# A change to a kernel

A Trainium2 kernel in Tile. Each change is traced through the code before it is run; then its result is given, and at the end why.

## The inputs

From the reference program:

~~~python
D_MODEL = 1024
BATCH = 1
SEQ = 256
DEPTH = 1
N_HEADS_A = 8
HEAD_DIM = 64
WIDTH_A = N_HEADS_A * HEAD_DIM
IDX_HEADS = 8
IDX_DIM = 64
TOPK_MAX = 256
N_HEADS_B = 8
WIDTH_B = N_HEADS_B * HEAD_DIM
N_BUCKETS = 32
MAX_DISTANCE = 128
PEER_HEADS = 8
N_KEYS = 128
N_EXPERTS = N_KEYS * N_KEYS
PEER_QDIM = 256
PEER_HALF = PEER_QDIM // 2
PEER_TOPK = 16
Q_BLOCK = 128
TOK_CHUNK = 128
EPS = 1e-6
IN_SPLIT_SIZES = (WIDTH_A, WIDTH_A, WIDTH_A,
                  IDX_HEADS * IDX_DIM, IDX_DIM, IDX_HEADS,
                  WIDTH_B, WIDTH_B, WIDTH_B,
                  D_MODEL, D_MODEL)
IN_WIDTH = 3 * WIDTH_A + IDX_HEADS * IDX_DIM + IDX_DIM + IDX_HEADS + 3 * WIDTH_B + 2 * D_MODEL
MEM_LEN = 256
CONV_CH = D_MODEL // 4
MOBA_WIDTH = D_MODEL // 2
N_MOBA_HEADS = MOBA_WIDTH // HEAD_DIM
GLA_WIDTH = D_MODEL // 4
N_GLA_HEADS = 4
GLA_DV = GLA_WIDTH // N_GLA_HEADS
GLA_DK = GLA_DV // 2
GLA_KEY_WIDTH = N_GLA_HEADS * GLA_DK
GLA_GATE_RANK = 16
GLA_CHUNK = 64
def setup_inputs(seed=0):
    out = dict(first_inputs(seed))
    for name, value in second_inputs(seed + 1).items():
        if name != "x":
            out[name + "_2"] = value
    return out
def setup_inputs(seed=0):
    import zlib
    import numpy as np
    out = dict(_drawn_inputs(seed))
    spreads = {}
    factors = {'b_ada': 3.869,
     'norm1_g': 3.13,
     'norm2_g': 2.907,
     'sc_conv_b_2': 6.102,
     'gla_b_gate_2': 8.0,
     'gla_norm_g_2': 4.015,
     'norm_xattn_g_2': 8.0,
     'norm_mem_g_2': 7.302,
     'ffn_conv_b_2': 23.552,
     'norm_ffn_g_2': 8.0}
    for name, (base, spread) in spreads.items():
        noise = np.random.default_rng([zlib.crc32(name.encode()), seed]).standard_normal(out[name].shape)
        drawn = base * np.exp(spread * noise) if base else spread * noise
        out[name] = __import__('jax').numpy.asarray(drawn.astype(out[name].dtype))
    for name, factor in factors.items():
        out[name] = (out[name] * factor).astype(out[name].dtype)
    return out
~~~

## The kernel

This version passes the check below. Parts that the changes do not touch are left out, as marked.

~~~python
import math
from contextlib import ExitStack
import numpy as np
import concourse.bass as bass
import concourse.tile as tile
from concourse import mybir
FT = mybir.dt.float32
FR = mybir.dt.float32r
BF = mybir.dt.bfloat16
U32 = mybir.dt.uint32
AF = mybir.ActivationFunctionType
OP = mybir.AluOpType
AX = mybir.AxisListType
PSUM = bass.MemoryType.PSUM
DRAM = bass.MemoryType.DRAM
T = 256
D = 1024
KT = 8
# ... lines 19 to 26 stand in the diff
ROUTE_PER = (1, 1, 2)
class Scratch:
    def __init__(self, flat):
        self.flat, self.at, self.names = flat, 0, {}
    def tile(self, shape, dtype, name=None, tag=None, bufs=1):
        key = (name, tuple(shape))
        views = self.names.setdefault(key, [])
        if len(views) < bufs:
            n = int(np.prod(shape[1:]))
            v = self.flat[:shape[0], self.at:self.at + n]
            self.at += n
            assert self.at <= self.flat.shape[1]
            if len(shape) == 3:
                v = v.rearrange("p (a b) -> p a b", b=shape[2])
            elif len(shape) == 4:
                v = v.rearrange("p (a b c) -> p a b c", b=shape[2], c=shape[3])
            views.append(v if dtype == FT else v.bitcast(dtype))
        else:
            views.append(views.pop(0))
        return views[-1]
class Turns:
    def __init__(self, scratch, turns):
        self.scratch, self.turns = scratch, turns
    def tile(self, shape, dtype, name=None, tag=None, bufs=None):
        return self.scratch.tile(shape, dtype, name="w_" + name, bufs=bufs or self.turns)
class Net:
    def __init__(self, ctx, tc, ap, dbg=None):
        self.ctx = ctx
        self.tc, self.nc, self.ap, self.dbg = tc, tc.nc, ap, dbg or (lambda *a: None)
        self.const = ctx.enter_context(tc.tile_pool(name="const", bufs=1))
        self.raw = ctx.enter_context(tc.tile_pool(name="raw", bufs=4))
        self.split_p = ctx.enter_context(tc.tile_pool(name="split", bufs=3))
        self.psp = ctx.enter_context(tc.tile_pool(name="ps", bufs=2, space=PSUM))
        self.hnp = ctx.enter_context(tc.tile_pool(name="hnp", bufs=1, side="right"))
        self.dram = ctx.enter_context(tc.tile_pool(name="dram", bufs=1, space=DRAM))
    def ps(self, shape, tag="mm"):
        return self.psp.tile(shape, FT, name="ps_" + tag, tag=tag, bufs={"acc": 4, "mm": 2, "sm": 2}[tag])
    def weights(self, src, eng="v", hl=None, behind=None):
        nc = self.nc
        raw = self.raw.tile([128, 1024], FT, name="wraw")
        nc.sync.dma_start(raw, src)
        h, l = hl or [self.split_p.tile([128, 1024], FR, name=n) for n in ("wh", "wl")]
        nc.scalar.activation(h, raw, AF.Copy)
        with self.tc.issue_after(behind.ins) if behind else ExitStack():
            (nc.vector if eng == "v" else nc.gpsimd).tensor_tensor(l, raw, h.bitcast(FT), op=OP.subtract)
        return h, l
    def hi_lo(self, name):
        return [self.hnp.tile([128, KT, T], FR, name=f"{name}{i}", tag=f"hn{i}") for i in range(2)]
    def split(self, h, l, src, chunk=512):
# ... lines 76 to 79 left out
        if len(src.shape) == 3:
            step = max(1, chunk // src.shape[2])
            for i in range(0, src.shape[1], step):
                s = slice(i, i + step)
                nc.scalar.activation(h[:, s], src[:, s], AF.Copy)
                nc.vector.tensor_tensor(l[:, s], src[:, s], h[:, s].bitcast(FT), op=OP.subtract)
        else:
            self.last_high = nc.scalar.activation(h, src, AF.Copy)
            nc.vector.tensor_tensor(l, src, h.bitcast(FT), op=OP.subtract)
    def split_scaled(self, h, l, src, g):
        nc = self.nc
        nc.scalar.activation(h, src, AF.Copy, scale=g)
        self.last_low = nc.vector.scalar_tensor_tensor(l, src, g, h.bitcast(FT), op0=OP.mult, op1=OP.subtract)
    def mm3(self, out, a, b, first, last, **kw):
        mm = self.nc.tensor.matmul
        mm(out, a[0], b[0], start=first, stop=False, **kw)
        mm(out, a[0], b[1], start=False, stop=False, **kw)
        self.last_mm = mm(out, a[1], b[0], start=False, stop=last, **kw)
    def fm_block(self, w, x, kts=KT, off=0, out=None):
        ps = self.ps([128, T]) if out is None else out
        for k in range(kts):
            o = off + k * 128
            self.mm3(ps, (w[0][:, o:o + 128], w[1][:, o:o + 128]), (x[0][:, k, :], x[1][:, k, :]),
                     k == 0, k == kts - 1)
        return ps
    def tm_block(self, src, x, ncol, engs, consume):
        per = 1024 // ncol
        ps = [self.ps([128, ncol], "acc") for _ in range(2)]
        for c in range(KT // per):
            w = self.weights(src[c], engs[c % 2])
            for i in range(per):
                k = c * per + i
                for tb in range(2):
                    t = slice(tb * 128, tb * 128 + 128)
                    self.mm3(ps[tb], (x[0][:, k, t], x[1][:, k, t]),
                             (w[0][:, i * ncol:(i + 1) * ncol], w[1][:, i * ncol:(i + 1) * ncol]),
                             k == 0, k == KT - 1)
        for tb in range(2):
            consume(tb, ps[tb])
# ... lines 119 to 141 left out
        ps = self.ps([128, 2], "sm")
        for tb in range(2):
# ... lines 144 to 156 left out
        ps = self.ps([128, 2, 128], "sm")
        for tb in range(2):
# ... lines 159 to 167 left out
    def constants(self):
# ... lines 169 to 173 left out
        self.ident = c.tile([128, 128], FT, name="ident")
        nc.vector.tensor_scalar(self.ident, diag, 0.0, None, op0=OP.is_equal)
# ... lines 176 to 180 left out
        self.vecs = c.tile([128, 7, 8], FT, name="vecs")
        self.b_ada = c.tile([128, 48], FT, name="b_ada")
        self.mod = c.tile([128, 48], FT, name="mod")
        self.gs = c.tile([128, 2, 8], FT, name="gs")
    def load_cond(self, pool):
        nc = self.nc
        row = pool.tile([1, D], FT, name="crow")
        nc.sync.dma_start(row, self.ap["c"])
        self.cond = pool.tile([128, D], FT, name="cond")
        for z in range(2):
            cs = slice(512 * z, 512 * z + 512)
            ps = self.ps([128, 512], "mm")
            nc.tensor.matmul(ps, self.ones[0:1, :], row[:, cs], start=True, stop=True)
            self.last_act = nc.scalar.activation(self.cond[:, cs], ps, AF.Silu)
        self.condd = self.dram.tile([1, D], FT, name="condd")
        nc.scalar.dma_start(self.condd, self.cond[0:1, :])
    def ada_one(self, pool, j, w=None):
        nc = self.nc
        if w is None:
            w = self.raw.tile([128, D], FT, name="wraw")
        nc.sync.dma_start(w, self.ap["w_ada"][j])
        junk = pool.tile([128, D], FT, name="junk")
        self.last_ada = nc.vector.scalar_tensor_tensor(junk, w, 1.0, self.cond, op0=OP.mult, op1=OP.mult,
                                                       accum_out=self.mod[:, j:j + 1])
    def ada_end(self, j0, j1):
        self.nc.vector.tensor_add(self.mod[:, j0:j1], self.mod[:, j0:j1], self.b_ada[:, j0:j1])
    def adaln(self, pool, y, r):
        nc = self.nc
        hl = self.hi_lo("hn2")
        for k in range(KT):
            z = pool.tile([128, T], FT, name="hn", tag="yt", bufs=2)
            nc.vector.tensor_mul(z, y[:, k], r)
            shift = self.mod[:, 24 + k:25 + k]
            nc.scalar.activation(hl[0][:, k], z, AF.Identity, bias=shift)
            nc.vector.scalar_tensor_tensor(hl[1][:, k], z, shift, hl[0][:, k].bitcast(FT), op0=OP.add, op1=OP.subtract)
        return hl
    def first_mixer(self):
        nc, tc, ap = self.nc, self.tc, self.ap
        with ExitStack() as es:
            x1 = es.enter_context(tc.tile_pool(name="x1", bufs=1, side="right"))
            x = self.x = x1.tile([128, KT, T], FT, name="x")
            P = es.enter_context(tc.tile_pool(name="m1", bufs=1))
            A = es.enter_context(tc.tile_pool(name="m1a", bufs=1))
            self.cm = P.tile([128, 256], FT, name="cm")
            nc.vector.tensor_scalar(self.cm, self.relx, 0.0, NEG, op0=OP.is_gt, op1=OP.mult)
# ... lines 226 to 229 left out
            self.load_cond(A)
            sq = P.tile([128, KT, T], FT, name="sqs", tag="bias1")
            for k in range(0, KT, 2):
# ... lines 233 to 235 left out
                    pair = nc.vector.tensor_add(sq[:, k - 2:k], sq[:, k - 2:k], sq[:, k:k + 2])
            nc.scalar.dma_start(self.vecs, self.ap["vecs"])
            nc.scalar.dma_start(self.b_ada, self.ap["b_ada"])
            self.table = self.exp_ln_table(self.last_act)
            ps = self.ps([128, T], "sm")
            for i, k in enumerate((0, 1, 4, 5)):
                nc.tensor.matmul(ps, self.ones, sq[:, k], start=i == 0, stop=i == 3)
# ... lines 243 to 338 stand in the diff
                nc.tensor.transpose(ps[:, tb], wiT[64:72, tb * 128:tb * 128 + 128], self.ident[64:72, 64:72])
            nc.vector.tensor_copy(wi, ps)
            with tc.issue_after(qi_last.ins):
                bk = P.tile([32, 384], FT, name="bk")
                nc.scalar.dma_start(bk, ap["bucket"])
                rb = P.tile([32, 8], FT, name="rb")
                nc.scalar.dma_start(rb, ap["rel_bias"])
                ps = self.ps([128, 384], "sm")
# ... lines 347 to 350 left out
                nc.scalar.dma_start(line, rr)
                rows = self.dram.tile([128, 8 * 384], FT, name="rows")[:, :]
                nc.scalar.dma_start(rows, bass.AP(tensor=line.tensor, offset=line.offset, ap=[[0, 128], [1, 8 * 384]]))
                bias = []
                for tb in range(2):
                    n = 128 * (tb + 1)
                    b = P.tile([128, 8, n], FT, name=f"bias{tb}")
# ... lines 358 to 368 stand in the diff
                    rv = rel[:, :nh * n].rearrange("p (a b) -> p a b", b=n)
                    nc.scalar.activation(rv, ps, AF.Relu)
                    for i in range(nh):
# ... lines 372 to 416 stand in the diff
            while todo:
                behind()
            self.ada_end(16, 40)
            mg = self.hi_lo("mg")
            for j2 in range(4):
                wa = self.weights(ap["w_proj"][2 * j2], "g")
                wb = self.weights(ap["w_proj"][2 * j2 + 1])
                for i in range(2):
                    j = 2 * j2 + i
                    pa = self.fm_block(wa, ya, 4, i * 512)
                    m = W.tile([128, T], FT, name="m")
                    nc.vector.tensor_mul(m, pa, sg[0][:, j])
                    pb = self.fm_block(wb, yb, 4, i * 512)
                    m2 = W.tile([128, T], FT, name="m2")
                    nc.vector.tensor_mul(m2, pb, sg[1][:, j])
# ... lines 432 to 434 left out
            gs = self.gs[:, 1]
            nc.vector.scalar_tensor_tensor(gs, self.mod[:, 32:40], 1.0, self.vecs[:, 1], op0=OP.add, op1=OP.mult)
            y2 = P.tile([128, KT, T], FT, name="y2", tag="sga")
            for j in range(8):
                ps = self.fm_block(self.weights(ap["w_out"][j]), mg)
                nc.vector.scalar_tensor_tensor(x[:, j], ps, self.mod[:, 16 + j:17 + j], x[:, j],
                                               op0=OP.mult, op1=OP.add)
                self.squares(P, tot, x, j)
                nc.vector.tensor_scalar(y2[:, j], x[:, j], gs[:, j:j + 1], None, op0=OP.mult)
            self.dbg("x_mix1", x)
            self.xd = self.dram.tile([128, KT, T], FT, name="xd")
            nc.scalar.dma_start(self.xd, x)
# ... lines 447 to 453 stand in the diff
            for i in range(per):
# ... lines 455 to 464 stand in the diff
        sts = [P.tile([128, 3, H], FT, name=f"st{tb}") for tb in range(2)]
        def group(tb, h0, ps):
            lg, st = lgs[tb], sts[tb]
            nh = ps.shape[1]
            hs = slice(h0, h0 + 2 * nh - 1, 2)
            src = logits(tb, lg, hs, ps)
            nc.vector.tensor_reduce(st[:, 0, hs], src, axis=AX.X, op=OP.max)
            nc.vector.tensor_scalar(st[:, 0, hs], st[:, 0, hs], -1.0 if scale is None else scale[:, 1, tb:tb + 1],
                                    None, op0=OP.mult)
            for i in range(nh):
                h = h0 + 2 * i
                nc.scalar.activation(lg[:, h], src[:, i], AF.Exp, bias=st[:, 0, h:h + 1],
                                     scale=1.0 if scale is None else scale[:, 0, tb:tb + 1],
                                     accum_out=st[:, 1, h:h + 1])
            nc.vector.reciprocal(st[:, 2, hs], st[:, 1, hs])
            for i in range(nh):
                h = h0 + 2 * i
                nc.vector.tensor_scalar(lg[:, h], lg[:, h], st[:, 2, h:h + 1], None, op0=OP.mult)
            if ready is None:
                todo.append((tb, hs))
            elif h0 % 2:
                todo.append((tb, slice(h0 - 1, h0 + 1)))
        for g in [slice(0, H // 2)] if ready is None else [slice(i, i + 1) for i in range(H // 2)]:
# ... lines 488 to 495 stand in the diff
            hl = range(H)[hs]
# ... lines 497 to 503 stand in the diff
                    nc.vector.tensor_copy(dst[sb][:, hs, o:o + 128], t[:, sb])
# ... lines 505 to 511 stand in the diff
        for hp in range(H // 2):
            ps = self.ps([128, T], "sm")
            for p in range(2):
                h = 2 * hp + p
# ... lines 516 to 524 stand in the diff
        for p in range(2):
            s = slice(64 * p, 64 * p + 64)
            z = self.ps([128, 384], "acc")
            nc.tensor.matmul(z[:, :256], kb[s, hp, :128], qb[s, hp], start=True, stop=True)
            self.last_mm = nc.tensor.matmul(z[:, 256:], kb[s, hp, 128:], qb[s, hp, 128:], start=True, stop=True)
            zs.append(z)
        yield
        az = W.tile([128, 2, 384], FT, name="az")
        lb = W.tile([128, 2, 384], FT, name="lb")
        l1 = W.tile([128, 2, 384], FT, name="l1")
        for p in range(2):
            nc.scalar.activation(az[:, p], zs[p], AF.Abs)
        nc.scalar.activation(az, az, AF.Exp, scale=-1.0)
        nc.scalar.activation(az, az, AF.Ln, bias=1.0)
        for p in range(2):
            nc.vector.scalar_tensor_tensor(lb[:, p], zs[p], 0.0, az[:, p], op0=OP.min, op1=OP.subtract)
# ... lines 541 to 543 left out
        up = self.upper[:, None, None, :].to_broadcast([128, 2, 2, 128])
        nc.vector.tensor_mul(diag(l1), diag(l1), up)
        yield
        pss = []
        for p in range(2):
            ps = self.ps([128, 384], "sm")
            nc.tensor.matmul(ps, self.lower, l1[:, p], start=True, stop=False, skip_group_check=True)
            self.last_mm = nc.tensor.matmul(ps[:, 128:256], self.ones, l1[:, p, 256:], start=False, stop=True,
                                            skip_group_check=True)
            pss.append(ps)
        yield
        for p in range(2):
            nc.vector.tensor_add(lb[:, p], lb[:, p], pss[p])
        self.last_stick = nc.scalar.activation(lb, lb, AF.Exp)
        nc.vector.tensor_mul(diag(lb), diag(lb), up)
        yield
        ps = self.ps([128, T], "sm")
        for p in range(2):
            s = slice(64 * p, 64 * p + 64)
            h = 2 * hp + p
            nc.tensor.matmul(ps[s], vb[:, 0, 64 * h:64 * h + 64], lb[:, p, :256], start=True, stop=False,
                             skip_group_check=True)
            self.last_mm = nc.tensor.matmul(ps[s, 128:], vb[:, 1, 64 * h:64 * h + 64], lb[:, p, 256:], start=False,
                                            stop=True, skip_group_check=True)
        yield
        self.split(yb[0][:, hp], yb[1][:, hp], ps)
    def peer(self):
        nc, tc, ap = self.nc, self.tc, self.ap
        hn = self.hn2
        P = self.ctx.enter_context(tc.tile_pool(name="p1", bufs=1))
        with ExitStack() as es:
            W = es.enter_context(tc.tile_pool(name="p1w", bufs=2))
            big = P.tile([128, 128, T], FT, name="big")
            flat = big.rearrange("p a b -> p (a b)")
            tail = Scratch(flat[:, 16384:])
# ... lines 579 to 583 left out
            ws = [self.weights(ap["peer_wq"][j], "g") for j in range(FIRST)]
            pss = [self.ps([128, T], "acc") for _ in range(FIRST)]
            for k in range(KT):
                o = slice(k * 128, k * 128 + 128)
                for ps, w in zip(pss, ws):
                    self.mm3(ps, (w[0][:, o], w[1][:, o]), (hn[0][:, k], hn[1][:, k]), k == 0, k == KT - 1)
            for j in range(16):
                ps = pss[j] if j < FIRST else self.fm_block(self.weights(ap["peer_wq"][j]), hn)
                nc.scalar.activation(q[:, j], ps, AF.Copy)
# ... lines 593 to 596 left out
            nc.gpsimd.tensor_copy(io4, io[:, :, None].to_broadcast([128, 128, 4]))
# ... lines 598 to 608 left out
            def topk(tb):
# ... lines 610 to 612 left out
                    ps = self.ps([128, 4, 128], "acc")
# ... lines 614 to 653 left out
            def gates(tb):
# ... lines 655 to 660 left out
                ps = self.ps([128, 3, 128], "sm")
                for c in range(3):
                    nc.tensor.transpose(ps[:, c], ie[:, c], self.ident)
                ts = slice(tb * 128, tb * 128 + 128)
# ... lines 665 to 695 left out
                    ps = self.ps([128, 4, 128], "sm")
# ... lines 697 to 719 left out
            acc = [self.ps([128, 2, T], "acc") for _ in range(4)]
# ... lines 721 to 725 left out
            def v_part(e, j, c, w):
                self.mm3(acc[j // 2][:, j % 2], (w[0][:, 128 * j:128 * j + 128], w[1][:, 128 * j:128 * j + 128]),
                         (c[:, 0], c[:, 1]), e == 0 and j % 2 == 0, e == 127, skip_group_check=True)
# ... lines 729 to 772 left out
    def second_mixer(self):
# ... lines 774 to 780 left out
        P = self.late
        W = Turns(P, 2)
        hl = self.h3
        wsrc = ap["w_in2"]
        nb = [0]
        ahead = []
# ... lines 787 to 790 left out
        def project(behind=None):
            w, i = load()
            ps = self.ps([128, T], ("mm", "acc", "acc")[i % 3])
            with tc.issue_after(behind.ins) if behind else ExitStack():
                return self.fm_block(w, hl, out=ps)
        for _ in range(4):
# ... lines 797 to 825 left out
        def blk(dst, rs):
            ps = ahead.pop(0) if ahead else project()
            nc.vector.tensor_mul(dst, ps[:dst.shape[0]], rs[:dst.shape[0]])
        def fm(name, n, rs):
            t = P.tile([128, n, T], FT, name=name)
            for j in range(n):
                blk(t[:, j], rs)
            return t
        def tm(name):
            t = P.tile([128, 2, 512], FT, name=name)
            self.tm_block(wsrc[nb[0]:nb[0] + 4], hl, 512, "gg",
                          lambda tb, ps: nc.scalar.activation(t[:, tb], ps, AF.Identity, scale=rc[:, tb:tb + 1]))
            nb[0] += 4
            return t
# ... lines 840 to 864 left out
        steps = self.probs(P, q, k, 8, True, [P.tile([128, 8, 128 * (tb + 1)], FT, name=f"mlg{tb}") for tb in range(2)],
# ... lines 866 to 875 left out
        for j in range(2):
# ... lines 877 to 887 left out
            pT = [next(steps) for _ in range(4 if j else 2)][-1]
# ... lines 889 to 901 left out
    def gla(self, P, W, y, lr, gq, gk):
        nc, ap = self.nc, self.ap
        L = Scratch(P.flat[:, :2 * D])
# ... lines 905 to 910 left out
        ps = self.ps([128, T], "sm")
        nc.tensor.matmul(ps, gw, lr, start=True, stop=True)
        az = P.tile([128, T], FT, name="gaz")
        b = P.tile([128, T], FT, name="gcum")
        nc.scalar.activation(az, ps, AF.Abs, bias=gb)
        nc.scalar.activation(az, az, AF.Exp, scale=-1.0)
        nc.scalar.activation(az, az, AF.Ln, bias=1.0)
        nc.vector.tensor_scalar(b, ps, gb, 0.0, op0=OP.add, op1=OP.min)
# ... lines 919 to 928 left out
        nc.scalar.activation(eb, b, AF.Exp, scale=i16)
        nc.scalar.activation(kd, b, AF.Exp, scale=-i16)
# ... lines 931 to 939 left out
        ps = self.ps([128, 2, 128], "sm")
        for tb in range(2):
# ... lines 942 to 947 left out
            ps = self.ps([128, T], "sm")
# ... lines 949 to 963 left out
        pas = [self.ps([128, 2, 64], "acc") for _ in range(4)]
# ... lines 965 to 974 left out
        po = self.ps([128, 2, 4, 64], "sm")
# ... lines 976 to 998 left out
        sg = L.tile([128, 2, 256], FT, name="gsg")
        nc.scalar.activation(sg, gvo[:, :, 256:], AF.Exp, scale=-1.0)
        nc.vector.tensor_scalar(sg, sg, 1.0, None, op0=OP.add)
# ... lines 1002 to 1007 left out
        ps = self.ps([128, 2, T], "sm")
# ... lines 1009 to 1036 left out
    def add_norm(self, x, j, ps, g, hl, tot, eng=None):
# ... lines 1038 to 1041 left out
    def xattn(self):
        nc, tc, ap = self.nc, self.tc, self.ap
        x = self.x
        P = Scratch(self.late.flat[:, 8208:16384])
        W = Turns(P, 2)
# ... lines 1047 to 1050 left out
        def ready(j):
# ... lines 1052 to 1058 left out
        *_, p = self.probs(P, q, self.mk, 4, False, [P.tile([128, 4, T], FT, name=f"xlg{tb}") for tb in range(2)],
# ... lines 1060 to 1067 left out
                ps = self.fm_block(w, y, 2, i * 256, self.ps([128, T], ("mm", "acc", "acc")[i % 3]))
                self.add_norm(x, 4 * c + i, ps, 6, *self.h5, eng=nc.gpsimd)
        self.dbg("x_xattn", x)
    def ffn(self):
# ... lines 1072 to 1074 left out
        P = Scratch(self.late.flat[:, 16384:])
        W = Turns(P, 3)
# ... lines 1077 to 1089 left out
        acc = [[self.ps([128, 512], "acc") for _ in range(2)] for _ in range(2)]
        def product(i, z, tag, behind=None):
            w = self.weights(ap["ffn_up"][2 * i + z], "vg"[z ^ (i < 2)], behind=behind)
            return self.fm_block(w, hl, out=self.ps([128, T], tag))
# ... lines 1094 to 1113 left out
        def transpose_x(tb):
            for j0 in range(0, 8, 4):
                ps = self.ps([128, 4, 128], "sm")
                for j in range(4):
                    nc.tensor.transpose(ps[:, j], x[:, j0 + j, tb * 128:tb * 128 + 128], self.ident)
                nc.scalar.activation(xt[:, tb, j0 * 128:j0 * 128 + 512], ps.rearrange("p a b -> p (a b)"), AF.Copy)
        early = [product(0, 0, "mm")]
        with tc.issue_after(self.last_mm.ins):
            sums = self.square_sum(tot)
        early.append(product(0, 1, "mm", self.last_low))
        r = self.spread(P, self.rstd(P, sums), "rstd")
        c = up(0, early)
        for i in range(1, NB - 1):
# ... lines 1127 to 1129 left out
            w = self.weights(ap["ffn_down"][i - 1])
# ... lines 1131 to 1136 left out
        two = [(i, c, self.weights(ap["ffn_down"][i], "g")) for i, c in two]
        xf = P.tile([128, 2, D], FT, name="xf")
        for tb in range(2):
            ss = W.tile([128, 4], FT, name="oss")
            for z in range(2):
                for i, c, w in two:
                    down(i, c, w, tb, z)
                cs = slice(512 * z, 512 * z + 512)
                nc.vector.tensor_add(xt[:, tb, cs], acc[tb][z], xt[:, tb, cs])
                jk = W.tile([128, 512], FT, name="ojk")
# ... lines 1147 to 1149 left out
            nc.vector.tensor_scalar(ss[:, 2:3], ss[:, 2:3], 1.0 / D, EPS, op0=OP.mult, op1=OP.add)
            self.rsqrt(W, ss[:, 3:4], ss[:, 2:3], [128, 1])
            for z in range(2):
                cs = slice(512 * z, 512 * z + 512)
                if z:
                    nc.scalar.activation(xf[:, tb, cs], xf[:, tb, cs], AF.Copy, scale=ss[:, 3:4])
# ... lines 1156 to 1165 left out
def _fm(w, cols):
    k = w.shape[0] // 128
    b = w[:, cols].reshape(k, 128, len(cols) // 128, 128)
    return b.transpose(2, 1, 0, 3).reshape(len(cols) // 128, 128, k * 128)
def _tm(w, cols):
    per = 1024 // len(cols)
    b = w[:, cols].reshape(8 // per, per, 128, len(cols))
    return b.transpose(0, 2, 1, 3).reshape(8 // per, 128, 1024)
# ... lines 1174 to 1181 left out
def prepare(inputs):
    i = {k: np.asarray(v) for k, v in inputs.items()}
    ar = np.arange
    o = {}
    o["x"] = i["x"][0].T.reshape(8, 128, 256).transpose(1, 0, 2)
    o["mem"] = i["mem_2"][0].T.reshape(8, 128, 256).transpose(1, 0, 2)
    o["c"] = i["c"]
    o["w_ada"] = i["w_ada"][0].T.reshape(48, 128, 1024)
    o["b_ada"] = _col(i["b_ada"][0])
    o["vecs"] = np.stack([_col(v) for v in (
        i["norm1_g"][0], i["norm2_g"][0], i["final_g"], i["norm_mix_g_2"][0], i["norm_xattn_g_2"][0],
        i["norm_mem_g_2"][0], i["norm_ffn_g_2"][0])], axis=1)
# ... lines 1194 to 1200 stand in the diff
    pa = _fm(i["w_proj_a"][0], ar(1024)).reshape(4, 2, 128, 512).transpose(0, 2, 1, 3)
    pb = _fm(i["w_proj_b"][0], ar(1024)).reshape(4, 2, 128, 512).transpose(0, 2, 1, 3)
    o["w_proj"] = np.stack([pa, pb], axis=1).reshape(8, 128, 1024)
    o["w_out"] = _fm(i["w_out"][0], ar(1024))
    o["peer_wq"] = _fm(i["peer_wq"][0], ar(2048))
    o["sub_keys"] = i["peer_sub_keys"][0].reshape(16, 128, 128).transpose(2, 0, 1)
    o["peer_u"] = i["peer_u"][0].reshape(128, 128, 8, 128).transpose(1, 3, 2, 0).reshape(128, 128, 1024)
    o["peer_v"] = i["peer_v"][0].reshape(128, 128, 1024).transpose(1, 0, 2)
    w = i["w_in_2"][0]
    lr = np.concatenate([ar(3072, 3088), ar(3072 - 112, 3072)])
    cv = np.concatenate([np.concatenate([ar(256 + 128 * j, 384 + 128 * j), ar(512 + 128 * j, 640 + 128 * j),
                                         ar(128 * j, 128 * j + 128)]) for j in range(2)])
    gvo = ar(768 + 1536 + 256, 768 + 1536 + 256 + 512)
    o["w_in2"] = np.concatenate([
        _fm(w, lr), _fm(w, ar(2304, 2560)), _fm(w, ar(768, 1280)), _tm(w, gvo), _fm(w, ar(1280, 1792)),
        _tm(w, ar(1792, 2304)), _fm(w, cv)])
# ... lines 1217 to 1220 left out
    o["w_out2"] = _fm(i["w_out_2"][0], ar(1024))
    o["xq"] = _fm(i["xattn_wq_2"][0], ar(256))
    wkv = i["xattn_wkv_2"][0]
    o["xkv"] = np.concatenate([_fm(wkv, ar(256)), _tm(wkv, ar(256, 512))])
    o["xo"] = _fm(i["xattn_wo_2"][0], ar(1024)).reshape(2, 4, 128, 256).transpose(0, 2, 1, 3).reshape(2, 128, 1024)
    a = np.concatenate([ar(2752), ar(2688, 2752)]).reshape(22, 1, 128)
    up = np.concatenate([a, a + 2752], 1).reshape(-1)
    o["ffn_up"] = _fm(i["ffn_w_up_2"][0], up)
# ... lines 1229 to 1233 left out
def kernel(**inputs):
    import concourse.bacc as bacc
    from concourse.bass_utils import run_bass_kernel_spmd
# ... lines 1237 to 1240 left out
    ap["out"] = nc.dram_tensor("out_0_dram", (T, D), FT, kind="ExternalOutput").ap()
    with tile.TileContext(nc) as tc, ExitStack() as ctx:
        Net(ctx, tc, ap).run()
    r = run_bass_kernel_spmd(nc, [{f"in_{k}_dram": a for k, a in arrays.items()}], core_ids=[0])
    return r.results[0]["out_0_dram"].reshape(1, T, D)
~~~

## The check

Each version is built for the chip and then run in the instruction-level simulator with its race detector on. The run must end, and the outputs must be finite and agree with the reference within bounds. A version can fail by a data race, a semaphore race, a deadlock, NaN or inf, wrong values, a read of memory that it has not written, or a refusal by the build. The simulator fills memory that was never written with NaN and refuses most reads of bytes that still belong to an earlier tile. Tile gives a tile its slot at its first write; tiles of one tag take their slots in the order in which the code first writes them, while other ready work may be reordered; a deadlock over slots is found when the kernel is built. The race detector takes semaphore waits and drains, with what follows from them, as order. Queue order serves between TensorE's matmuls and transposes, except in the row-tile case below; on another engine it does not order a compute instruction's write after an earlier compute instruction's read, whatever the distance. It also counts as data races, when nothing orders them, two engines on one PSUM bank and 32-partition quadrant, reads included; two matmuls from different row tiles of one tiling mode into one bank and quadrant; and two Pool instructions in which different Q7 cores both read or both write the same 16 partitions, the cores being counted from each operand's start partition. A wait on an engine's compute instruction covers its earlier compute instructions. Most reads of SBUF or PSUM bytes last written under another tensor's name are refused, padding included.

## Change 1, to the kernel above

~~~diff
--- before.py
+++ after.py
@@ -19,8 +19,9 @@
 EPS = 1e-6
 NEG = -3.0e38
 TAKEN = -3.4e38
-ORDER = "awawawawwawawawa"
-STICKS = "01ggg0gg1g20gg1g3g2g3gg2gg3"
+ORDER = "wawawvawavwawavwawavw"
+LOWS = "gvggvggvggvgg"
+PLAN = "ijjaaaavvvvssqksqkqksssqkssssss" + "01ggg0gg1g20gg1g3g2g3gg2gg3"
 SPLIT = 4
 FIRST = 2
 N_PRE = (33, 37, 40)
@@ -243,96 +244,137 @@
             r = P.tile([128, T], FT, name="rstd")
             n1 = Scratch(P.tile([128, 3 * T], FT, name="norm1", tag="kx"))
             ms = n1.tile([128, T], FT, name="ms")
+            rows = [Scratch(P.tile([128, 2 * D], FT, name=f"ada{i}", tag=t)) for i, t in enumerate(("sgb", "bias1"))]
+            def ada_row(k, j):
+                self.ada_one(A, j, rows[k % 2].tile([128, D], FT, name="ada", bufs=2))
             with tc.issue_after(pair.ins):
-                self.ada_one(A, 8)
+                ada_row(0, 8)
             with tc.issue_after(self.last_ada.ins):
                 mean = nc.vector.tensor_scalar(ms, ps, 1.0 / D, EPS, op0=OP.mult, op1=OP.add)
             with tc.issue_after(mean.ins):
-                self.ada_one(A, 0)
+                ada_row(0, 0)
             with tc.issue_after(self.last_ada.ins):
                 self.rsqrt(n1, r, ms, [128, T])
+            norm_exp = self.last_exp
             bg = P.tile([128, KT], FT, name="bg")
             nc.vector.scalar_tensor_tensor(bg, self.b_ada[:, 8:16], 1.0, self.vecs[:, 0], op0=OP.add, op1=OP.mult)
             xr = P.tile([128, KT, T], FT, name="xr", tag="sga")
             for k in range(0, KT, 2):
-                nc.gpsimd.tensor_tensor(xr[:, k:k + 2], x[:, k:k + 2], r[:, None, :].to_broadcast([128, 2, T]),
-                                        op=OP.mult)
+                (nc.gpsimd if k else nc.vector).tensor_tensor(
+                    xr[:, k:k + 2], x[:, k:k + 2], r[:, None, :].to_broadcast([128, 2, T]), op=OP.mult)
             hn = self.hi_lo("hn0")
             qi = P.tile([128, 4, T], FT, name="qi", tag="qx")
             ki = P.tile([128, T], FT, name="ki")
             wiT = P.tile([128, T], FT, name="wiT")
             ka = P.tile([128, 4, T], FT, name="ka", tag="kx")
+            first, parts, lows, heads = [], [], [], {}
+            known = 0
+            F = tc.tile_pool(name="m1f", bufs=1)
+            f = F.__enter__()
             spare = [P.tile([128, 2, D], FR, name=f"w0{i}", tag=t) for i, t in enumerate(("pT0", "hm1"))]
             spare = [[t[:, i] for t in spare] for i in range(2)]
             spare += [[P.tile([128, D], FR, name="w0" + t, tag=t) for t in ts]
                       for ts in (("pT1", "bias0"), ("ya0", "ya1"), ("yb0", "yb1"), ("va", "vb"))]
-            first = []
-            def first_block():
-                i = len(first)
-                w = self.weights(ap["w_in"][i], "g", spare.pop() if spare else None)
-                first.append((w, self.ps([128, T], "acc" if i < 4 else "mm" if i < 6 else "sm")))
-                for k in range(known):
-                    first_product(i, k)
-            def first_product(i, k):
-                w, ps = first[i]
+            spare += [[f.tile([128, D], FR, name=f"w0{i}{j}") for j in range(2)] for i in range(3)]
+            banks = [self.ps([128, 2, T], t) for t in ("acc", "acc", "mm", "mm", "sm")]
+            vacc = [self.ps([128, 512], "acc") for _ in range(2)]
+            nlow = iter(LOWS)
+            def product(bank, out, l, r, last):
+                if bank in heads:
+                    with tc.issue_after(heads[bank].ins):
+                        self.last_mm = nc.tensor.matmul(out, l, r, start=False, stop=last, skip_group_check=True)
+                else:
+                    heads[bank] = nc.tensor.matmul(out, l, r, start=True, stop=last, skip_group_check=True)
+            def block_part(i, k, a, b):
                 o = slice(k * 128, k * 128 + 128)
-                self.mm3(ps, (w[0][:, o], w[1][:, o]), (hn[0][:, k], hn[1][:, k]), k == 0, k == KT - 1)
-            known = 0
-            low = None
+                product(i // 2, banks[i // 2][:, i % 2], first[i][a][:, o], hn[b][:, k], a == 1 and k == KT - 1)
+            def v_part(c, a, b):
+                for k in (2 * c, 2 * c + 1):
+                    for tb in range(2):
+                        product(8 + tb, vacc[tb], hn[b][:, k, tb * 128:tb * 128 + 128],
+                                parts[c][a][:, (k % 2) * 512:(k % 2) * 512 + 512], a == 1 and k == KT - 1)
+            def flush():
+                for p in lows:
+                    p()
+                lows.clear()
             for e in ORDER:
+                if e == "a":
+                    k = known
+                    if k:
+                        ada_row(k, 8 + k)
+                        ada_row(k, k)
+                    self.ada_end(k, k + 1)
+                    nc.vector.scalar_tensor_tensor(self.gs[:, 0, k:k + 1], self.mod[:, 8 + k:9 + k],
+                                                   self.vecs[:, 0, k:k + 1], bg[:, k:k + 1], op0=OP.mult, op1=OP.add)
+                    y = P.tile([128, T], FT, name="y1", bufs=2)
+                    for t in (hn[0][:, k], y):
+                        nc.scalar.activation(t, xr[:, k], AF.Identity, scale=self.gs[:, 0, k:k + 1],
+                                             bias=self.mod[:, k:k + 1])
+                    nc.vector.tensor_tensor(hn[1][:, k], y, hn[0][:, k].bitcast(FT), op=OP.subtract)
+                    flush()
+                    for a, b in ((0, 0), (0, 1), (1, 0)):
+                        for i in range(len(first)):
+                            block_part(i, k, a, b)
+                    known += 1
+                    continue
+                c = len(parts)
+                with tc.issue_after(norm_exp.ins) if first else ExitStack():
+                    w = self.weights(ap["w_in"][len(first) if e == "w" else 9 + c], next(nlow),
+                                     spare.pop() if e == "w" else None)
                 if e == "w":
-                    first_block()
-                    continue
-                k = known
-                if k:
-                    self.ada_one(A, 8 + k)
-                    if low:
-                        low()
-                    self.ada_one(A, k)
-                self.ada_end(k, k + 1)
-                nc.vector.scalar_tensor_tensor(self.gs[:, 0, k:k + 1], self.mod[:, 8 + k:9 + k], self.vecs[:, 0, k:k + 1],
-                                               bg[:, k:k + 1], op0=OP.mult, op1=OP.add)
-                y = P.tile([128, T], FT, name="y1", bufs=2)
-                for t in (hn[0][:, k], y):
-                    nc.scalar.activation(t, xr[:, k], AF.Identity, scale=self.gs[:, 0, k:k + 1],
-                                         bias=self.mod[:, k:k + 1])
-                nc.vector.tensor_tensor(hn[1][:, k], y, hn[0][:, k].bitcast(FT), op=OP.subtract)
-                for i in range(len(first)):
-                    first_product(i, k)
-                known += 1
-            for i, (w, ps) in enumerate(first):
-                if i < 4:
-                    qi_last = nc.scalar.activation(qi[:, i], ps, AF.Copy)
-                elif i == 4:
-                    nc.scalar.activation(ki[:64], ps[:64], AF.Copy)
-                    nc.scalar.activation(ki[64:], ps[:64], AF.Copy)
-                    nc.scalar.activation(wiT[64:72], ps[64:72], AF.Copy, scale=64 ** -0.5 * 8 ** -0.5)
+                    i = len(first)
+                    first.append(w)
+                    flush()
+                    for k in range(known):
+                        block_part(i, k, 0, 0)
+                        block_part(i, k, 0, 1)
+                        lows.append(lambda i=i, k=k: block_part(i, k, 1, 0))
                 else:
-                    nc.scalar.activation(ka[:, i - 5], ps, AF.Copy)
+                    parts.append(w)
+                    flush()
+                    v_part(c, 0, 0)
+                    v_part(c, 0, 1)
+                    lows.append(lambda c=c: v_part(c, 1, 0))
+            flush()
+            F.__exit__(None, None, None)
+            for p in range(4):
+                qi_last = nc.scalar.activation((qi, ka)[p // 2][:, p % 2 * 2:p % 2 * 2 + 2], banks[p], AF.Copy)
+            ps = banks[4][:, 0]
+            nc.scalar.activation(ki[:64], ps[:64], AF.Copy)
+            nc.scalar.activation(ki[64:], ps[:64], AF.Copy)
+            nc.scalar.activation(wiT[64:72], ps[64:72], AF.Copy, scale=64 ** -0.5 * 8 ** -0.5)
+            va = P.tile([128, 2, 512], FT, name="va")
+            for tb in range(2):
+                nc.scalar.activation(va[:, tb], vacc[tb], AF.Copy)
             W = es.enter_context(tc.tile_pool(name="m1w", bufs=2))
-            wsrc = ap["w_in"]
-            nb = [8]
             todo = list(range(16, 40))
             def behind():
                 if todo:
                     self.ada_one(A, todo.pop(0))
-            def blk():
-                w = self.weights(wsrc[nb[0]], "g")
-                nb[0] += 1
-                if nb[0] > 17:
-                    behind()
-                return self.fm_block(w, hn)
-            def fm(name, n, scale=1.0):
-                t = P.tile([128, n, T], FT, name=name, tag=name[0] + "x")
-                for j in range(n):
-                    self.last_copy = nc.scalar.activation(t[:, j], blk(), AF.Copy, scale=scale)
-                return t
-            def tm(name):
-                t = P.tile([128, 2, 512], FT, name=name)
-                self.tm_block(wsrc[nb[0]:nb[0] + 4], hn, 512, "gg",
-                              lambda tb, ps: nc.scalar.activation(t[:, tb], ps, AF.Copy))
-                nb[0] += 4
-                return t
+            def blocks(j0, outs, scale=1.0, ahead=0):
+                for j, t in enumerate(outs):
+                    ps = self.fm_block(self.weights(ap["w_in"][j0 + j], "g"), hn)
+                    for _ in range(ahead):
+                        behind()
+                    yield
+                    nc.scalar.activation(t, ps, AF.Copy, scale=scale)
+                    yield
+            def chunks(j0, t):
+                pss = [self.ps([128, 512], "acc") for _ in range(2)]
+                for k in range(KT):
+                    if k % 2 == 0:
+                        w = self.weights(ap["w_in"][j0 + k // 2], "g")
+                    o = k % 2 * 512
+                    for tb in range(2):
+                        ts = slice(tb * 128, tb * 128 + 128)
+                        self.mm3(pss[tb], (hn[0][:, k, ts], hn[1][:, k, ts]), (w[0][:, o:o + 512], w[1][:, o:o + 512]),
+                                 k == 0, k == KT - 1)
+                    if k % 2:
+                        yield
+                        if k == KT - 1:
+                            for tb in range(2):
+                                nc.scalar.activation(t[:, tb], pss[tb], AF.Copy)
+                        yield
             wi = P.tile([128, 2, 8], FT, name="wi")
             ps = self.ps([128, 2, 8], "sm")
             for tb in range(2):
@@ -358,11 +400,11 @@
                     nc.scalar.dma_start(b, bass.AP(tensor=rows.tensor, offset=rows.offset + 255 - 128 * tb,
                                                    ap=[[8 * 384 - 1, 128], [384, 8], [1, n]]))
                     bias.append(b)
-            sel = []
-            for tb in range(2):
+            sel = [P.tile([128, 128 * (tb + 1)], FT, name=f"acc{tb}") for tb in range(2)]
+            def index(tb):
                 n = 128 * (tb + 1)
                 cm = self.cm[:, 256 - n:]
-                acc = P.tile([128, n], FT, name=f"acc{tb}")
+                acc = sel[tb]
                 def add(h0, ps):
                     rel = W.tile([128, 512], FT, name="rel")
                     nh = ps.shape[1]
@@ -372,45 +414,42 @@
                         h = h0 + 2 * i
                         nc.vector.scalar_tensor_tensor(acc, rv[:, i], wi[:, tb, h:h + 1], cm if h == 0 else acc,
                                                        op0=OP.mult, op1=OP.add)
-                self.scores(qi, ki, tb, n, slice(0, 4), add)
-                m8 = W.tile([128, 8], FT, name="m8")
-                for _ in range(8):
-                    nc.vector.max(out=m8, in_=acc)
-                    nc.vector.match_replace(out=acc, in_to_replace=m8, in_values=acc, imm_value=TAKEN)
-                nc.vector.tensor_scalar(acc, acc, TAKEN, -1.0e30, op0=OP.not_equal, op1=OP.mult)
-                nc.vector.tensor_add(acc, acc, cm)
-                sel.append(acc)
-            self.dbg("sel1", sel[1])
-            nc.scalar.activation(ka[:, 3], blk(), AF.Copy)
-            qa = fm("qa", 4)
-            va = tm("va")
+                def topk():
+                    m8 = W.tile([128, 8], FT, name="m8")
+                    for _ in range(8):
+                        nc.vector.max(out=m8, in_=acc)
+                        nc.vector.match_replace(out=acc, in_to_replace=m8, in_values=acc, imm_value=TAKEN)
+                    nc.vector.tensor_scalar(acc, acc, TAKEN, -1.0e30, op0=OP.not_equal, op1=OP.mult)
+                    nc.vector.tensor_add(acc, acc, cm)
+                return self.score_steps(qi, ki, tb, n, slice(0, 4), add, topk)
             def dsa(tb, lg, hs, ps):
                 d = lg[:, hs]
                 nc.vector.scalar_tensor_tensor(d, ps, 0.125, d, op0=OP.mult, op1=OP.add)
                 nc.vector.tensor_add(d, d, sel[tb][:, None, :].to_broadcast(list(ps.shape)))
                 return d
-            steps = self.probs(P, qa, ka, 8, True, bias, dsa)
-            next(steps)
-            qb = fm("qb", 4, 0.125)
-            pT = list(steps)[-1]
-            ya = [P.tile([128, 4, T], FR, name=f"ya{i}") for i in range(2)]
-            self.attend(W, ya, pT, va, 8)
-            kb = fm("kb", 4)
-            vb = tm("vb")
-            yb = [P.tile([128, 4, T], FR, name=f"yb{i}") for i in range(2)]
+            def attention():
+                pT = None
+                for pT in self.probs(P, qa, ka, 8, True, bias, dsa, fine=True):
+                    yield
+                yield from self.attend_steps(W, ya, pT, va, 8)
+            qa = P.tile([128, 4, T], FT, name="qa", tag="qx")
+            qk = P.tile([128, 2, 4, T], FT, name="qk", tag="hm1")
+            vb = P.tile([128, 2, 512], FT, name="vb")
+            ya, yb = [[P.tile([128, 4, T], FR, name=f"y{c}{i}") for i in range(2)] for c in "ab"]
             sg = [P.tile([128, 8, T], FT, name=nm) for nm in ("sga", "sgb")]
-            gates = iter([t[:, j] for t in sg for j in range(8)])
-            sticks = [self.stick(W, hp, qb, kb, vb, yb) for hp in range(4)]
-            for s in STICKS:
+            gates = blocks(29, [t[:, j] for t in sg for j in range(8)], ahead=2)
+            steps = {"i": index(0), "j": index(1), "a": blocks(13, [qa[:, j] for j in range(4)]),
+                     "q": blocks(17, [qk[:, 0, j] for j in range(4)], 0.125),
+                     "k": blocks(21, [qk[:, 1, j] for j in range(4)]), "v": chunks(25, vb), "s": attention(), "g": gates}
+            for hp in range(4):
+                steps[str(hp)] = self.stick(W, hp, qk[:, 0], qk[:, 1], vb, yb)
+            for c in PLAN:
                 with tc.issue_after(self.last_mm.ins):
-                    ps = blk() if s == "g" else next(sticks[int(s)])
-                if s == "g":
-                    nc.scalar.activation(next(gates), ps, AF.Copy)
-                else:
-                    next(sticks[int(s)], None)
+                    next(steps[c])
+                next(steps[c], None)
             mem = self.mem_prep(P)
-            for t in gates:
-                nc.scalar.activation(t, blk(), AF.Copy)
+            for _ in gates:
+                pass
             for t in sg:
                 with tc.issue_after(self.last_exp.ins), tc.issue_after(self.last_stick.ins):
                     self.last_act = nc.scalar.activation(t, t, AF.Sigmoid)
@@ -447,7 +486,7 @@
             self.table = self.exp_ln_table(self.last_act)
             self.hn2 = self.adaln(P, y2, self.spread(P, self.rstd(P, self.square_sum(tot)), "rstd"))
             self.mem_kv(P, mem)
-    def scores(self, q, k, tb, n, pairs, consume):
+    def score_steps(self, q, k, tb, n, pairs, consume, done=None):
         per = min(512 // n, pairs.stop - pairs.start)
         for g in range(pairs.start, pairs.stop, per):
             pss = [self.ps([128, per, n], "acc") for _ in range(2)]
@@ -455,10 +494,15 @@
                 for p in range(2):
                     s = slice(64 * p, 64 * p + 64)
                     kk = k[s, g + i, :n] if len(k.shape) == 3 else k[s, :n]
-                    self.nc.tensor.matmul(pss[p][:, i], q[s, g + i, tb * 128:tb * 128 + 128], kk, start=True, stop=True)
+                    self.last_mm = self.nc.tensor.matmul(pss[p][:, i], q[s, g + i, tb * 128:tb * 128 + 128], kk,
+                                                         start=True, stop=True)
+            yield
             for p in range(2):
                 consume(2 * g + p, pss[p])
-    def probs(self, P, q, k, H, causal, lgs, logits, scale=None, ready=None):
+            if done and g + per == pairs.stop:
+                done()
+            yield
+    def probs(self, P, q, k, H, causal, lgs, logits, scale=None, ready=None, fine=False):
         nc = self.nc
         dst = (P.tile([128, H, T], FT, name="pT0"), P.tile([128, H, 128 if causal else T], FT, name="pT1"))
         todo = []
@@ -488,8 +532,12 @@
             if ready is not None:
                 ready(g.start)
             for tb in range(2):
-                self.scores(q, k, tb, 128 * (tb + 1) if causal else T, g, lambda h0, ps: group(tb, h0, ps))
-        yield
+                for _ in self.score_steps(q, k, tb, 128 * (tb + 1) if causal else T, g,
+                                          lambda h0, ps: group(tb, h0, ps)):
+                    if fine:
+                        yield
+        if not fine:
+            yield
         for z, (tb, hs) in enumerate(todo):
             lg = lgs[tb]
             sbs = lg.shape[2] // 128
@@ -497,7 +545,9 @@
             t = self.ps([128, sbs, len(hl), 128], "sm" if ready is None or z % 2 == 0 else "mm")
             for sb in range(sbs):
                 for i, h in enumerate(hl):
-                    nc.tensor.transpose(t[:, sb, i], lg[:, h, sb * 128:sb * 128 + 128], self.ident)
+                    self.last_mm = nc.tensor.transpose(t[:, sb, i], lg[:, h, sb * 128:sb * 128 + 128], self.ident)
+            if fine:
+                yield
             for sb in range(sbs):
                 o = 0 if (sb == 1 and causal) else tb * 128
                 if sb and z >= SPLIT and ready is not None:
@@ -505,7 +555,10 @@
                 else:
                     nc.scalar.activation(dst[sb][:, hs, o:o + 128], t[:, sb], AF.Copy)
             yield dst
-    def attend(self, W, y, pT, v, H, scale=None):
+    def attend(self, *a):
+        for _ in self.attend_steps(*a):
+            pass
+    def attend_steps(self, W, y, pT, v, H):
         nc = self.nc
         p0, p1 = pT
         off = T - p1.shape[2]
@@ -516,9 +569,11 @@
                 s = slice(64 * p, 64 * p + 64)
                 nc.tensor.matmul(ps[s], v[:, 0, 64 * h:64 * h + 64], p0[:, h], start=True, stop=False,
                                  skip_group_check=True)
-                nc.tensor.matmul(ps[s, off:], v[:, 1, 64 * h:64 * h + 64], p1[:, h], start=False, stop=True,
-                                 skip_group_check=True)
+                self.last_mm = nc.tensor.matmul(ps[s, off:], v[:, 1, 64 * h:64 * h + 64], p1[:, h], start=False,
+                                                stop=True, skip_group_check=True)
+            yield
             self.split(y[0][:, hp], y[1][:, hp], ps)
+            yield
     def stick(self, W, hp, qb, kb, vb, yb):
         nc = self.nc
         zs = []
@@ -1194,7 +1249,7 @@
     w = i["w_in"][0]
     kiwi = np.concatenate([ar(2048, 2112), ar(2112, 2120), ar(2048, 2104)])
     o["w_in"] = np.concatenate([
-        _fm(w, ar(1536, 2048)), _fm(w, kiwi), _fm(w, ar(512, 1024)), _fm(w, ar(0, 512)), _tm(w, ar(1024, 1536)),
+        _fm(w, ar(1536, 2048)), _fm(w, ar(512, 1024)), _fm(w, kiwi), _tm(w, ar(1024, 1536)), _fm(w, ar(0, 512)),
         _fm(w, ar(2120, 2632)), _fm(w, ar(2632, 3144)), _tm(w, ar(3144, 3656)), _fm(w, ar(3656, 5704))])
     o["bucket"] = _bucket()
     o["rel_bias"] = i["rel_bias"]
~~~

### Trace

1. The diff, hunk by hunk.
- Constants: `ORDER` gains `v` events; `LOWS` picks the low-half engine; `PLAN` replaces `STICKS`.
- First block: ada rows move to Scratch tiles on tags `sgb` and `bias1`; pool `m1f` is opened and closed; five two-block PSUM tiles plus two `vacc`; `product` controls `start`; low products are deferred in `lows`.
- `blocks` and `chunks` become generators replacing `blk`/`fm`/`tm`.
- `index` becomes a generator; `qk` takes tag `hm1`, `vb` and `ya`/`yb` are declared early; `PLAN` drives all generators.
- `scores` becomes `score_steps`, with two yields per group; `probs` gains `fine`; `attend_steps` yields twice per head pair.
- `w_in` is reordered in `prepare`.

2. Are the weight events counted right? `ORDER` has `w` at positions 0,2,4,7,10,12,15,17,20, which is 9; `a` at 1,3,6,8,11,13,16,18, which is 8; `v` at 5,9,14,19, which is 4. `LOWS` has 13 letters, equal to 9+4. `spare` holds 2 + 4 + 3 = 9 pairs, one per `w`. At the four `v` events `known` is 2, 4, 6, 8, and `v_part(c)` needs k up to 2c+1 = 1, 3, 5, 7. Every high exists in time.

3. PSUM slots: `banks` takes acc 2, mm 2, sm 1, and `vacc` takes acc 2. Limits are acc 4, mm 2, sm 2, and each tile is 2 KiB or one bank. The earlier `mm` tiles of `load_cond` and the `sm` sum are released by their readers. The bank count fits.

4. Can one block's `start` erase its bank neighbour? The Trainium skill's PSUM page says that the first matmul's flag clears the bits of the whole 2 KiB bank in the written quadrants, and that a later matmul without it overwrites where bits are clear. `heads[bank]` is made once per bank, and all others sit under `tc.issue_after(heads[bank].ins)` with `start=False`. Block 1's first product therefore finds clear bits in its columns and overwrites. The flag appears once per bank, so no partial sum is lost.

5. Deferred lows: first trip, `w` appends block 0 with `known` 0, no products. Event `a` then makes all three products for k=0. Middle trip, the `w` at position 7 brings block 3 with k = 0..2: highs at once, lows queued and flushed at the next event. Last, block 8 queues eight lows and the trailing `flush()` issues them before `banks[4][:, 0]` is copied. Each of the nine blocks receives 8 × 3 products.

6. Row order in `prepare`: 0–3 qi, 4–7 ka, 8 kiwi, 9–12 va, 13–16 qa, 17–20 qb, 21–24 kb, 25–28 vb, 29–44 gates. The generators start at 13, 17, 21, 25, 29 and `9 + c` serves va. `(qi, ka)[p // 2]` pairs banks 0–1 with qi and 2–3 with ka. The indices agree.

7. Space and tags: `rows` are 8 KiB each on `sgb` and `bias1`, which already hold 8 × 256 fp32, 8 KiB. `qk` is 8 KiB on `hm1`, where a [128, 2, D] weight pair also fits. `m1f` adds 24 KiB but is closed before `m1w` opens; the latter's az, lb, l1 alone take 18 KiB doubled, `rel` 4 KiB, `m` and `m2` another 4 KiB. No clear growth of the peak shows.

8. Does `PLAN` run each generator to its end? Each letter does `next(steps[c])` and `next(steps[c], None)`, two yields.
- `index(0)`: n=128, per=4, one group, 2 yields: `i` once. `index(1)`: per=2, two groups, 4 yields: `jj`.
- `blocks` for a, q, k: 8 yields each; `PLAN` has 4 of each.
- `chunks`: k odd gives 2 yields, four times: `vvvv`.
- stick: 5 yields and an end, six segments: three entries each for 0, 1, 2, 3, as the string has.
- gates: 15 `g` in the string, the 16th by `for _ in gates`.

9. The attention generator needs its own count. `probs` with `fine=True` and `ready` None has one g, `slice(0, 4)`. tb=0 gives one group, 2 yields; tb=1 gives two groups, 4 yields: 6. `group` appends one `todo` per call: 2 for tb=0 and 4 for tb=1, so 6 entries. Each yields after the transposes and at `yield dst`: 12. `attend_steps` has `for hp in range(H // 2)` with two yields: 8. The total is 26, so 13 letters `s` are required.

10. The `s` letters in `ijjaaaa vvvv ss qk s qk qk sss qk ssssss` number 2 + 1 + 3 + 6 = 12; the second half of `PLAN` has none. Twelve entries consume 24 yields: entries 1–3 the scores, 4–9 the transposes, 10–12 head pairs 0, 1, 2 of attend. Head pair 3 is never started. Does any later line drain `steps["s"]`? After the loop come `mem_prep`, `for _ in gates`, the sigmoids and `while todo`. None touches it, where the old code called `self.attend(W, ya, pT, va, 8)` to its end.

11. Consequence: `self.split(y[0][:, hp], y[1][:, hp], ps)` never writes `ya[0][:, 3]` or `ya[1][:, 3]`. The projection `pa = self.fm_block(wa, ya, 4, i * 512)` reads `x[0][:, k, :]` for k = 0..3, thus k=3. The slots of tags `ya0` and `ya1` last held the weight tiles `w0ya0`, `w0ya1`, whose bytes carry another tile's name. The read is of another tile's data, on every schedule.

12. Remaining places. `qa` on `qx` follows qi, whose last readers are the `ijj` entries, ahead of `aaaa`. `stick` reads `qk` and `vb` after all `qkv` letters. `score_steps` puts the two row tiles p=0 and p=1 into different `pss` banks. The non-fine `probs` keeps one yield before the transposes, so the `next(steps)` counts of the second mixer hold. Callers of `attend` in left-out lines cannot be checked; its dropped `scale` was not used in the printed body.

13. Weighing: the start flags and slots close; the unfinished attention generator does not. It is certain and is met at the first `w_proj` product, before any value could be compared. The forecast is a refused read of `ya` bytes that still belong to the earlier weight tile.

Verdict before the run: it reads memory that it has not written, or goes out of bounds (chance of passing: 7 in 100).

### Result

The version read memory that it had not written, or went out of bounds.

~~~text
RuntimeError: Attempt to read data for sbuf tensor ya0_640 (id: 106) accessed memory that's potentially conflicting with
  - w0ya0_167 (line 276, 
~~~

## Trying a fix

Steps 9 to 11 found it: `ya0_640` is read where head pair 3 of `ya[0]` was never written, and `w0ya0_167` is the weight tile those bytes still belong to; the message is cut there. `PLAN` must supply a thirteenth `s`, before the sticks.

~~~diff
--- before.py
+++ after.py
@@ -22,5 +22,5 @@
 ORDER = "wawawvawavwawavwawavw"
 LOWS = "gvggvggvggvgg"
-PLAN = "ijjaaaavvvvssqksqkqksssqkssssss" + "01ggg0gg1g20gg1g3g2g3gg2gg3"
+PLAN = "ijjaaaavvvvssqksqkqksssqksssssss" + "01ggg0gg1g20gg1g3g2g3gg2gg3"
 SPLIT = 4
 FIRST = 2
~~~

Thirteen entries take 26 yields: 6 of scores, 12 of transposes, 8 of head pairs. The last one splits `ps` into column 3 of both `ya` tiles, so the projection reads only written bytes. The new entry takes one `sm` tile and reads it at once, so it holds no slot. What remains is a fault that the refused read hid, in the projections or in the left-out callers of `attend`. Chance of passing: 90 in 100.

The patched version passed the check.

The run confirms that the thirteenth `s` finishes `attention()` in the simulator; the patched version was not run on a chip. The patch cures the fault and gives up no part of the change. The cause's "must supply a thirteenth `s`, before the sticks" is too strong: the entry could come later, or `steps["s"]` be drained after the loop as `gates` is, ahead of the `w_proj` products. The callers of `attend` left out remain unread.

## Why change 1 failed

The rule that decides the case is that most reads of an earlier tile's bytes, the projection's here among them, are refused before the new tile has written them; it is the check's, and the count of advances is the code's. Before the change, `self.attend(W, ya, pT, va, 8)` was a straight call that ran all four head pairs, so no plan string could cut it short. A chip would be harmed too: the code would multiply leftover weights as the last two heads.

The trace in hindsight. The forecast was right. Step 9 decided it with its 26 yields, and step 10 counted the 12 letters; both recount correctly, and step 11 named the right tiles. Step 13 is loose where it says "met at the first `w_proj` product": the k = 0 part of that block reads what head pair 0 wrote, and k = 3 is the unwritten slice, as step 11 has it. Step 12's claim on the second mixer's `next(steps)` counts leans partly on left-out lines. The patched version, one letter longer, bears out the closed doubts on slots and space in the build, and on start flags in the simulator only.

To carry over. When a straight call is turned into a generator driven by a fixed plan string, count every yield through nested generators, divide by the advances per letter, and compare with the letters; then check that some line drains what remains.
